# A change to a kernel

A Trainium2 kernel in Tile. Each change is traced through the code before it is run; then its result is given, and at the end why.

## The inputs

From the reference program:

~~~python
D_MODEL = 1024
BATCH = 1
SEQ = 1024
DEPTH = 2
DEC_BATCH = 8
DEC_SEQ = 8
PAST_LEN = 4096
PAGE_SIZE = 128
HEAD_DIM = 64
N_HEADS = 8
N_KV_HEADS = 2
KV_WIDTH = N_KV_HEADS * HEAD_DIM
WINDOW = 128
ATTN_BLOCK = 128
ROPE_THETA = 500000.0
ROPE_DIMS = HEAD_DIM // 4
ATTN_WIDTH = N_HEADS * HEAD_DIM
GMLP_WIDTH = D_MODEL - ATTN_WIDTH
GMLP_GROUPS = 4
GMLP_GW = GMLP_WIDTH // GMLP_GROUPS
CHUNK = 128
MIX_WIDTH = ATTN_WIDTH + GMLP_WIDTH
IN_WIDTH = ATTN_WIDTH + 2 * KV_WIDTH + 2 * GMLP_WIDTH
IN_SPLITS = (ATTN_WIDTH, ATTN_WIDTH + KV_WIDTH, ATTN_WIDTH + 2 * KV_WIDTH,
             ATTN_WIDTH + 2 * KV_WIDTH + GMLP_WIDTH)
D_FF = 2816
CONV_W = 3
EPS = 1e-6
NEG = -1e30
kernel_name = 'hymba_swa_sink_gmlp_convffn_adaln_step'
_drawn_inputs = setup_inputs
def setup_inputs(seed: int = 0) -> dict:
    key = jax.random.key(seed)
    ks = jax.random.split(key, 32)
    f32 = jnp.float32
    nrm = lambda k, shape, s: jax.random.normal(k, shape, f32) * s
    return {
        'x_prompt': nrm(ks[0], (BATCH, SEQ, D_MODEL), 1.0),
        'x_sample': nrm(ks[1], (DEC_BATCH, DEC_SEQ, D_MODEL), 1.0),
        'cache_k': nrm(ks[2], (DEPTH, DEC_BATCH, WINDOW, N_KV_HEADS, HEAD_DIM), 1.0),
        'cache_v': nrm(ks[3], (DEPTH, DEC_BATCH, WINDOW, N_KV_HEADS, HEAD_DIM), 1.0),
        'cache_conv': nrm(ks[4], (DEPTH, DEC_BATCH, CONV_W - 1, 2 * D_FF), 1.0),
        'c_prompt': nrm(ks[5], (BATCH, D_MODEL), 1.0),
        'c_sample': nrm(ks[6], (DEC_BATCH, D_MODEL), 1.0),
        'w_ada': nrm(ks[7], (DEPTH, D_MODEL, 6 * D_MODEL), 0.5 * D_MODEL ** -0.5),
        'b_ada': nrm(ks[8], (DEPTH, 6 * D_MODEL), 0.02),
        'g_attn': 1.0 + nrm(ks[9], (DEPTH, D_MODEL), 0.02),
        'w_in': nrm(ks[10], (DEPTH, D_MODEL, IN_WIDTH), D_MODEL ** -0.5),
        'g_q': 1.0 + nrm(ks[11], (DEPTH, HEAD_DIM), 0.02),
        'g_k': 1.0 + nrm(ks[12], (DEPTH, HEAD_DIM), 0.02),
        'sinks': nrm(ks[13], (DEPTH, N_HEADS), 1.0),
        'ln_g': 1.0 + nrm(ks[14], (DEPTH, GMLP_GROUPS, GMLP_GW), 0.02),
        'ln_b': nrm(ks[15], (DEPTH, GMLP_GROUPS, GMLP_GW), 0.02),
        'w_s': nrm(ks[16], (DEPTH, GMLP_GROUPS, CHUNK, CHUNK), CHUNK ** -0.5),
        'b_s': 1.0 + nrm(ks[17], (DEPTH, GMLP_GROUPS, CHUNK), 0.1),
        'w_out': nrm(ks[18], (DEPTH, MIX_WIDTH, D_MODEL), MIX_WIDTH ** -0.5),
        'g_ffn': 1.0 + nrm(ks[19], (DEPTH, D_MODEL), 0.02),
        'w_ffn_in': nrm(ks[20], (DEPTH, D_MODEL, 2 * D_FF), D_MODEL ** -0.5),
        'conv_w': nrm(ks[21], (DEPTH, CONV_W, 2 * D_FF), CONV_W ** -0.5),
        'conv_b': nrm(ks[22], (DEPTH, 2 * D_FF), 0.02),
        'w_ffn_out': nrm(ks[23], (DEPTH, D_FF, D_MODEL), D_FF ** -0.5),
    }
def setup_inputs(seed=0):
    import zlib
    import numpy as np
    out = dict(_drawn_inputs(seed))
    spreads = {}
    factors = {'g_q': 8.0,
     'g_k': 8.427,
     'sinks': 64.0,
     'ln_g': 8.213,
     'ln_b': 8.169,
     'g_ffn': 2.93,
     'conv_b': 7.014}
    for name, (base, spread) in spreads.items():
        noise = np.random.default_rng([zlib.crc32(name.encode()), seed]).standard_normal(out[name].shape)
        drawn = base * np.exp(spread * noise) if base else spread * noise
        out[name] = __import__('jax').numpy.asarray(drawn.astype(out[name].dtype))
    for name, factor in factors.items():
        out[name] = (out[name] * factor).astype(out[name].dtype)
    return out
~~~

## The kernel

This version passes the check below. Parts that the changes do not touch are left out, as marked.

~~~python
from contextlib import ExitStack
import concourse.bass as bass
import concourse.tile as tile
from concourse import mybir
from concourse._compat import with_exitstack
F32 = mybir.dt.float32
F32R = mybir.dt.float32r
I32 = mybir.dt.int32
AF = mybir.ActivationFunctionType
ALU = mybir.AluOpType
AX = mybir.AxisListType
PSUM = bass.MemoryType.PSUM
DRAM = bass.MemoryType.DRAM
P = 128
D = 1024
KD = D // P
NP = 1024
NSEQ = 8
DT = 8
NS = NSEQ * DT
T = NP + NS
DEPTH = 2
HD = 64
DFF = 2816
NF = DFF // P
NCH = 2 * NF
EPS = 1e-6
NEG = -1e30
MAGIC = float(0x5F3759DF)
THIRDS = ((0, 384), (384, 384), (768, 320))
NT = 9
U_ZV, U_ZU, U_QKV, U_O, U_FI, U_FO = 0, 4, 8, 14, 22, 66
NUNIT = 88
C_ID, C_ONE, C_CUR, C_MCUR, C_MPRV, C_BLK, C_COS, C_SIN = 0, 128, 256, 384, 512, 640, 704, 848
NCST = 992
L_BADA, L_GA, L_GF, L_CW, L_CB, L_GQ, L_GK, L_SINK, L_SINKS = 0, 48, 56, 64, 196, 240, 304, 368, 376
NLC = 380
@with_exitstack
def hybrid_decoder_kernel(
    ctx: ExitStack,
    tc: tile.TileContext,
    x_t, w, w_ada, c_t, cst, lc, ws, ln, bs, cache_k, cache_v, smask, halo,
    y, o_kp, o_vp, o_cp, o_ks, o_vs, o_g, o_cs,
):
    nc = tc.nc
    cp = ctx.enter_context(tc.tile_pool(name="cp", bufs=1))
    wp = ctx.enter_context(tc.tile_pool(name="wp", bufs=1))
    hp = ctx.enter_context(tc.tile_pool(name="hp", bufs=1))
    bp = ctx.enter_context(tc.tile_pool(name="bp", bufs=1))
    sp = ctx.enter_context(tc.tile_pool(name="sp", bufs=2))
    ps = ctx.enter_context(tc.tile_pool(name="ps", bufs=4, space=PSUM))
    dp = ctx.enter_context(tc.tile_pool(name="dp", bufs=1, space=DRAM))
    NB = 18
    def big(shape, dt, nm):
        return bp.tile(shape, dt, tag="b", name=nm, bufs=NB)
    def bank(tag, nm):
        return ps.tile([P, 512], F32, tag=tag, name=nm, bufs=4)
    def after(inst, prev):
        tc.add_manual_dep(
            inst.ins, prev.ins.name,
            mybir.DependencyInfo(mybir.DependencyClass.NoSync, mybir.DependencyReason.DATA),
            reason="issue order")
    cs = cp.tile([P, NCST], F32, name="cs")
    ident = cs[:, C_ID:C_ID + P]
    ones = cs[:, C_ONE:C_ONE + P]
# ... lines 66 to 69 left out
    cact = cp.tile([P, KD, 32], F32, name="cact")
# ... lines 71 to 74 left out
    mods = {}
    def load_lc(l):
        lcs[l] = cp.tile([P, NLC], F32, tag="lc", name=f"lc{l}", bufs=2)
        nc.sync.dma_start(out=lcs[l], in_=lc[l])
        mods[l] = cp.tile([P, 48, 9], F32, tag="mod", name=f"mod{l}", bufs=2)
    def ada(l, q, use_big=False):
        pm = bank("at", f"ada{l}{q}")
        for k in range(KD):
            if use_big:
                raw = big([P, 1024], F32, f"rb{l}{q}{k}")
            else:
                raw = wp.tile([P, 1024], F32, tag="raw", name=f"ra{l}{q}{k}", bufs=2)
            nc.sync.dma_start(out=raw, in_=w_ada[l, q, k])
            for j in range(4):
                nc.tensor.matmul(pm[32 * j:32 * j + 32, :256], lhsT=cact[:, k, :],
                                 rhs=raw[:, 256 * j:256 * j + 256],
                                 start=(k == 0), stop=(k == KD - 1))
        sb = sp.tile([P, 256], F32, tag="adasb", name=f"adasb{l}{q}", bufs=1)
        nc.vector.tensor_copy(sb, pm[:, :256])
        pt = bank("at", f"adat{l}{q}")
        for i in range(2):
            nc.tensor.transpose(pt[:, i * P:(i + 1) * P], sb[:, i * P:(i + 1) * P], ident)
        out = mods[l][:, 8 * q:8 * q + 8, :].rearrange("p (j i) t -> p i j t", i=2)
        src = pt[:, :256].rearrange("p (i j t) -> p i j t", i=2, j=4)[:, :, :, :9]
        b = lcs[l][:, L_BADA + 8 * q:L_BADA + 8 * q + 8].rearrange("p (j i) -> p i j", i=2)
        for i in range(2):
            nc.vector.tensor_tensor(out=out[:, i], in0=src[:, i],
                                    in1=b[:, i].unsqueeze(2).to_broadcast([P, 4, 9]), op=ALU.add)
    def unit(l, u):
        raw = wp.tile([P, 1024], F32, tag="raw", name=f"r{l}_{u}", bufs=2)
        nc.sync.dma_start(out=raw, in_=w[l, u])
        wh = wp.tile([P, 1024], F32R, tag="wh", name=f"wh{l}_{u}", bufs=6)
        wl = wp.tile([P, 1024], F32R, tag="wl", name=f"wl{l}_{u}", bufs=6)
        nc.scalar.activation(out=wh, in_=raw, func=AF.Copy)
        nc.vector.tensor_tensor(out=wl, in0=raw, in1=wh.bitcast(F32), op=ALU.subtract)
        return wh, wl
    def rsq(out, x, n, nm):
        y0 = sp.tile([P, n], F32, tag=f"ry{n}", name=f"ry{nm}", bufs=1)
        t0 = sp.tile([P, n], F32, tag=f"rt{n}", name=f"rt{nm}", bufs=1)
        nc.vector.tensor_scalar(out=y0.bitcast(I32), in0=x.bitcast(I32), scalar1=1, scalar2=None,
                                op0=ALU.logical_shift_right)
        nc.vector.tensor_scalar(out=y0.bitcast(I32), in0=y0.bitcast(I32), scalar1=-1.0, scalar2=MAGIC,
                                op0=ALU.mult, op1=ALU.add)
        for i in range(3):
            nc.vector.tensor_tensor(out=t0, in0=y0, in1=y0, op=ALU.mult)
            nc.vector.scalar_tensor_tensor(out=t0, in0=t0, scalar=-0.5, in1=x, op0=ALU.mult, op1=ALU.mult)
            nc.vector.scalar_tensor_tensor(out=out if i == 2 else y0, in0=t0, scalar=1.5, in1=y0,
                                           op0=ALU.add, op1=ALU.mult)
    def split(h, lo, x):
        nc.scalar.activation(out=h, in_=x, func=AF.Copy)
        nc.vector.tensor_tensor(out=lo, in0=x, in1=h.bitcast(F32), op=ALU.subtract)
    def h_tiles(t, nm):
        n = THIRDS[t][1]
        tag = "2" if t == 2 else ""
        bufs = 1 if t == 2 else 2
        hh = hp.tile([P, KD, n], F32R, tag="hh" + tag, name=f"hh{nm}{t}", bufs=bufs)
        hl = hp.tile([P, KD, n], F32R, tag="hl" + tag, name=f"hl{nm}{t}", bufs=bufs)
        return hh, hl
    def square_add(acc, xm, t, m, nm):
        o, n = THIRDS[t]
        if m == 0:
            nc.scalar.activation(out=acc[:, o:o + n], in_=xm[:, o:o + n], func=AF.Square)
        else:
            sq = sp.tile([P, 384], F32, tag="nsq", name=f"nsq{nm}{t}{m}", bufs=2)
            nc.scalar.activation(out=sq[:, :n], in_=xm[:, o:o + n], func=AF.Square)
            nc.vector.tensor_tensor(out=acc[:, o:o + n], in0=acc[:, o:o + n], in1=sq[:, :n], op=ALU.add)
    def norm(l, t, xs, acc, goff, qsh, qsc, nm):
        o, n = THIRDS[t]
        A = norm_scale(l, goff, qsc, nm) if t == 0 else norm_a[0]
        norm_a[0] = A
        sh = mods[l][:, 8 * qsh:8 * qsh + 8, :]
        pt = bank("at", f"nrm{nm}{t}")
        nj = (n + P - 1) // P
        ms = sp.tile([P, 3], F32, tag="ms", name=f"ms{nm}{t}")
        rr = sp.tile([P, 3], F32, tag="rr", name=f"rr{nm}{t}")
        for j in range(nj):
            m = min(P, n - j * P)
            nc.tensor.matmul(pt[:m, j:j + 1], lhsT=acc[:, o + j * P:o + j * P + m], rhs=ones[:, :1],
                             start=True, stop=True)
        if n < nj * P:
            nc.vector.memset(ms, 1.0)
            nc.vector.tensor_scalar(out=ms[:, :nj - 1], in0=pt[:, :nj - 1], scalar1=1.0 / D, scalar2=EPS,
                                    op0=ALU.mult, op1=ALU.add)
            m = n - (nj - 1) * P
            nc.vector.tensor_scalar(out=ms[:m, nj - 1:nj], in0=pt[:m, nj - 1:nj], scalar1=1.0 / D,
                                    scalar2=EPS, op0=ALU.mult, op1=ALU.add)
        else:
            nc.vector.tensor_scalar(out=ms, in0=pt[:, :nj], scalar1=1.0 / D, scalar2=EPS,
                                    op0=ALU.mult, op1=ALU.add)
        rsq(rr, ms, 3, f"n{nm}{t}")
        rb = bank("at", f"nrb{nm}{t}")
        for j in range(nj):
            m = min(P, n - j * P)
            dg = sp.tile([P, P], F32, tag="dg", name=f"dg{nm}{t}{j}", bufs=2)
            nc.vector.tensor_scalar(out=dg, in0=ident, scalar1=rr[:, j:j + 1], scalar2=None, op0=ALU.mult)
            nc.tensor.matmul(rb[:, j * P:j * P + m], lhsT=ones, rhs=dg[:, :m], start=True, stop=True)
        hh, hl = h_tiles(t, nm)
        np_ = min(n, NP - o)
        for k in range(KD):
            hf = big([P, 384], F32, f"hf{nm}{t}{k}")
            nc.vector.tensor_tensor(out=hf[:, :n], in0=xs[k][:, o:o + n], in1=rb[:, :n], op=ALU.mult)
            nc.vector.tensor_scalar(out=hf[:, :np_], in0=hf[:, :np_], scalar1=A[:, k, :1],
                                    scalar2=sh[:, k, :1], op0=ALU.mult, op1=ALU.add)
            if np_ < n:
                v = hf[:, np_:n].rearrange("p (s i) -> p s i", i=DT)
                nc.vector.tensor_tensor(out=v, in0=v, in1=A[:, k, 1:].unsqueeze(2).to_broadcast([P, NSEQ, DT]),
                                        op=ALU.mult)
                nc.vector.tensor_tensor(out=v, in0=v, in1=sh[:, k, 1:].unsqueeze(2).to_broadcast([P, NSEQ, DT]),
                                        op=ALU.add)
            split(hh[:, k, :], hl[:, k, :], hf[:, :n])
        return hh, hl
    norm_a = [None]
    def norm_scale(l, goff, qsc, nm):
        A = sp.tile([P, KD, 9], F32, tag="A", name=f"A{nm}", bufs=2)
        nc.vector.scalar_tensor_tensor(
            out=A, in0=mods[l][:, 8 * qsc:8 * qsc + 8, :], scalar=1.0,
            in1=lcs[l][:, goff:goff + 8].unsqueeze(2).to_broadcast([P, KD, 9]), op0=ALU.add, op1=ALU.mult)
        return A
    def residual(l, t, xm, pt, q, m, nm):
        o, n = THIRDS[t]
        g = mods[l][:, 8 * q + m, :]
        np_ = min(n, NP - o)
        nc.vector.scalar_tensor_tensor(out=xm[:, o:o + np_], in0=pt[:, :np_], scalar=g[:, :1],
                                       in1=xm[:, o:o + np_], op0=ALU.mult, op1=ALU.add)
        if np_ < n:
            tmp = sp.tile([P, NSEQ, DT], F32, tag="res", name=f"res{nm}{m}")
            nc.vector.tensor_tensor(out=tmp, in0=pt[:, np_:n].rearrange("p (s i) -> p s i", i=DT),
                                    in1=g[:, 1:].unsqueeze(2).to_broadcast([P, NSEQ, DT]), op=ALU.mult)
            xv = xm[:, NP:].rearrange("p (s i) -> p s i", i=DT)
            nc.vector.tensor_tensor(out=xv, in0=xv, in1=tmp, op=ALU.add)
    def mm3(pt, lh, ll, rh, rl, first, last):
        nc.tensor.matmul(pt, lhsT=lh, rhs=rh, start=first, stop=False)
        nc.tensor.matmul(pt, lhsT=lh, rhs=rl, start=False, stop=False)
        nc.tensor.matmul(pt, lhsT=ll, rhs=rh, start=False, stop=last)
    def chunk3(pts, wh, wl, k, rh, rl, first, last, thirds=(0, 1, 2)):
        for lhsT, r, f, e in ((wh, rh, first, False), (wh, rl, False, False), (wl, rh, False, last)):
            for t in thirds:
                n = THIRDS[t][1]
                nc.tensor.matmul(pts[t][:, :n], lhsT=lhsT, rhs=r[t][:, k, :], start=f, stop=e)
    tags = ["mm", "at"]
    load_lc(0)
    xs = []
    for m in range(KD):
        xm = big([P, T], F32, f"x0_{m}")
        nc.sync.dma_start(out=xm, in_=x_t[m])
        xs.append(xm)
    ada(0, 1, True)
    ada(0, 0, True)
    acc = big([P, T], F32, "acc0")
    for t in range(3):
        for m in range(KD):
            square_add(acc, xs[m], t, m, "i")
    for l in range(DEPTH):
        L = lcs[l]
        if l + 1 < DEPTH:
            load_lc(l + 1)
        if l > 0:
            xd = dp.tile([KD, P, T], F32, tag="xd", name=f"xd{l}")
            for m in range(KD):
                nc.sync.dma_start(out=xd[m], in_=xs[m])
            x_src = xd
        else:
            x_src = x_t
        h = [norm(l, t, xs, acc, L_GA, 0, 1, f"a{l}") for t in range(3)]
        HH = [a for a, _ in h]
        HL = [b for _, b in h]
        def htile(j):
            t = min(j // 3, 2)
            o = (960 if j == 8 else j * P) - THIRDS[t][0]
            return t, o
# ... lines 245 to 252 left out
        nc.sync.dma_start(out=lnt, in_=ln[l])
        bst = big([P, 4, P + NS], F32, f"bs{l}")
        nc.sync.dma_start(out=bst, in_=bs[l])
        zb = [big([P, T], F32, f"zb{l}_{g}") for g in range(4)]
        uz = [unit(l, U_ZV + i) for i in range(4)]
        for j in range(NT):
            t, o = htile(j)
            pt = bank("mm", f"zv{l}_{j}")
            for k in range(KD):
                wh = uz[k // 2][0].rearrange("p (k n) -> p k n", k=2)[:, k % 2]
# ... lines 263 to 266 left out
            st = sp.tile([P, 4, 6], F32, tag="bst", name=f"bst{l}_{j}")
            mv = sp.tile([P, 4, 2], F32, tag="bmv", name=f"bmv{l}_{j}")
# ... lines 269 to 271 left out
            vr = sp.tile([P, 4], F32, tag="vr", name=f"vr{l}_{j}")
            rs = sp.tile([P, 4], F32, tag="rs", name=f"rs{l}_{j}")
# ... lines 274 to 288 left out
                                        in1=bst[:, g, :P] if j < 8 else bst[:, g, P:], op=ALU.add)
            if j == 8:
                nc.sync.dma_start(out=o_g[l], in_=gf[64:])
        for g in range(4):
            wh, wl = unit(l, U_ZU + g)
            pts = [bank(tags[g % 2], f"zu{l}_{g}{t}") for t in range(3)]
            for k in range(KD):
                chunk3(pts, wh[:, k * P:(k + 1) * P], wl[:, k * P:(k + 1) * P], k, HH, HL, k == 0, k == KD - 1)
            gu = big([P, T], F32, f"gu{l}_{g}")
            for t, (o, n) in enumerate(THIRDS):
                nc.scalar.activation(out=gu[:, o:o + n], in_=pts[t][:, :n], func=AF.Gelu_apprx_tanh)
                nc.vector.tensor_tensor(out=zb[g][:, o:o + n], in0=zb[g][:, o:o + n], in1=gu[:, o:o + n],
                                        op=ALU.mult)
        if l == 0:
            for q in (2, 3, 4, 5):
                ada(0, q)
        uq = [unit(l, U_QKV + i) for i in range(6)]
        mixs = [None] * 3
        kpair = {}
        kpt = [None]
        va = big([P, 8, P], F32, f"va{l}")
        vt = {j: va[:, j] for j in range(8)}
        ablk = {}
        gqk = (L[:, L_GQ:L_GQ + HD], L[:, L_GK:L_GK + HD])
        def new_pair(b):
            if b % 2 == 0:
                kpt[0] = big([P, 2, 2, 256], F32R, f"kp{l}_{b}")
            kpair[b] = (kpt[0][:, b % 2, 0], kpt[0][:, b % 2, 1])
        new_pair(0)
        for a in kpair[0]:
            nc.vector.memset(a[:, :P].bitcast(F32), 0.0)
        def mix_attn(t):
            o, n = THIRDS[t]
            hh, hl = mixs[t]
            for j in range(3 * t, min(3 * t + 3, NT)):
                a = ablk[j]
                oo = j * P - o
                m = P if j < 8 else NS
                split(hh[:, 0:4, oo:oo + m], hl[:, 0:4, oo:oo + m], a[:, :, :m])
        def mix_gmlp(t):
            o, n = THIRDS[t]
            hh, hl = mixs[t]
            for g in range(4):
                split(hh[:, 4 + g, :], hl[:, 4 + g, :], zb[g][:, o:o + n])
        last = None
        for j in range(NT):
            t, o = htile(j)
            pq = bank("mm", f"q{l}_{j}")
            pk = bank("mm", f"k{l}_{j}")
            for k in range(KD):
# ... lines 339 to 350 left out
            ss = sp.tile([P, 10], F32, tag="ss", name=f"ss{l}_{j}")
            nc.vector.tensor_reduce(out=ss, in_=sq, axis=AX.X, op=ALU.add)
            nc.vector.tensor_scalar(out=ss, in0=ss, scalar1=1.0 / HD, scalar2=EPS, op0=ALU.mult, op1=ALU.add)
            qr = sp.tile([P, 10], F32, tag="qr", name=f"qr{l}_{j}")
# ... lines 355 to 358 left out
                nc.vector.tensor_tensor(out=v, in0=src[:, :(b - a) * HD].rearrange("p (h d) -> p h d", d=HD),
                                        in1=qr[:, a:b].unsqueeze(2).to_broadcast([P, b - a, HD]), op=ALU.mult)
                nc.vector.tensor_tensor(out=v, in0=v, in1=gg.unsqueeze(1).to_broadcast([P, b - a, HD]), op=ALU.mult)
            ta = sp.tile([P, 10, 16], F32, tag="ta", name=f"ta{l}_{j}", bufs=1)
            tb = sp.tile([P, 10, 16], F32, tag="tb", name=f"tb{l}_{j}", bufs=1)
            nc.vector.tensor_tensor(out=ta, in0=qk[:, :, :16],
                                    in1=cos_t[:, j].unsqueeze(1).to_broadcast([P, 10, 16]), op=ALU.mult)
            nc.vector.tensor_tensor(out=tb, in0=qk[:, :, :16],
                                    in1=sin_t[:, j].unsqueeze(1).to_broadcast([P, 10, 16]), op=ALU.mult)
            nc.vector.tensor_tensor(out=qk[:, :, 0:8], in0=ta[:, :, 0:8], in1=tb[:, :, 8:16], op=ALU.subtract)
            nc.vector.tensor_tensor(out=qk[:, :, 8:16], in0=ta[:, :, 8:16], in1=tb[:, :, 0:8], op=ALU.add)
            if j == 8:
                smp = big([P, 512], F32, f"smp{l}")
                vt[j] = smp[:, :P]
            v = vt[j]
            nc.scalar.activation(out=v, in_=pk[:, P:256], func=AF.Copy)
            if j == 7:
                nc.sync.dma_start(out=o_kp[l], in_=qk[:, 8:10])
                nc.sync.dma_start(out=o_vp[l], in_=v)
            if j == 8:
                nc.sync.dma_start(out=o_ks[l], in_=qk[64:, 8:10])
                nc.sync.dma_start(out=o_vs[l], in_=v[64:])
            qf = qk.rearrange("p h d -> p (h d)")
            pkt = bank("at", f"kt{l}_{j}")
            nc.tensor.transpose(pkt[:, :P], qf[:, 512:640], ident)
            pqt = bank("at", f"qt{l}_{j}")
            for c in range(4):
                nc.tensor.transpose(pqt[:, c * P:(c + 1) * P], qf[:, c * P:(c + 1) * P], ident)
            if j < 8:
# ... lines 388 to 414 left out
                mx = sp.tile([P, 8], F32, tag="mx", name=f"mx{l}_{j}")
                nc.vector.tensor_reduce(out=mx, in_=comb, axis=AX.X, op=ALU.max)
                sink = L[:, L_SINK:L_SINK + 8]
                rows, nr, width = comb, 8, P
            else:
                kts = smp[:, P:2 * P]
                nc.scalar.activation(out=kts, in_=pkt[:, :P], func=AF.Copy)
                qsv = smp[:, 2 * P:]
                qts = qsv.rearrange("p (s c i) -> p s c i", s=8, c=4)
                nc.vector.tensor_copy(
                    qts, pqt.rearrange("p (c t) -> p c t", c=4)[:, :, 64:].rearrange("p c (s i) -> p s c i", i=DT))
                sm = big([P, 2, 256], F32, f"sm{l}")
                after(nc.sync.dma_start(out=sm, in_=smask), last)
                ck = big([P, NSEQ, P], F32, f"ck{l}")
                after(nc.sync.dma_start(out=ck, in_=cache_k[l]), last)
                cv_ = big([P, NSEQ, P], F32, f"cv{l}")
                after(nc.sync.dma_start(out=cv_, in_=cache_v[l]), last)
                comb = big([P, 4, 256], F32, f"cb{l}_{j}")
                for g in range(2):
                    r = slice(64 * g, 64 * g + 64)
# ... lines 435 to 445 left out
                mx = sp.tile([P, 4], F32, tag="mx4", name=f"mx{l}_{j}")
# ... lines 447 to 449 left out
            ng = sp.tile([P, nr], F32, tag=f"ng{nr}", name=f"ng{l}_{j}")
            nc.vector.scalar_tensor_tensor(out=ng, in0=mx, scalar=HD ** -0.5, in1=sink, op0=ALU.mult, op1=ALU.max)
            es = sp.tile([P, nr], F32, tag=f"es{nr}", name=f"es{l}_{j}")
# ... lines 453 to 455 left out
            sums = sp.tile([P, nr], F32, tag=f"sums{nr}", name=f"sums{l}_{j}")
# ... lines 457 to 460 left out
            nc.vector.reciprocal(out=sums, in_=sums)
            nc.vector.tensor_tensor(out=rows, in0=rows, in1=sums.unsqueeze(2).to_broadcast([P, nr, width]),
                                    op=ALU.mult)
            if j % 2 == 0:
                abt = big([P, 2, 4, P], F32, f"ab{l}_{j}")
            ab = abt[:, j % 2]
            ablk[j] = ab
            pav = bank("at", f"av{l}_{j}")
            if j < 8:
                for g in range(2):
# ... lines 471 to 481 left out
                    nc.tensor.matmul(pav[r, :], lhsT=vt[j][:, r], rhs=pc[:, 0], start=True, stop=(j == 0))
                    if j > 0:
                        nc.tensor.matmul(pav[r, :], lhsT=vt[j - 1][:, r], rhs=pc[:, 1], start=False, stop=True)
                last = nc.scalar.activation(out=ab, in_=pav.rearrange("p (c q) -> p c q", c=4), func=AF.Copy)
            else:
                for hf in range(2):
                    ptr = bank("at", f"pts{l}_{hf}")
# ... lines 489 to 494 left out
                    for g in range(2):
                        r = slice(64 * g, 64 * g + 64)
                        nc.tensor.matmul(pav[r, P * hf:P * hf + P], lhsT=vt[j][:, r], rhs=pc[:, 2 * g + 1],
                                         start=True, stop=False)
                        for s in range(4):
                            nc.tensor.matmul(pav[r, P * hf + 32 * s:P * hf + 32 * s + 32],
                                             lhsT=cv_[:, 4 * hf + s, r], rhs=pc[:, 2 * g, 32 * s:32 * s + 32],
                                             start=False, stop=(s == 3))
                av = pav[:, :256].rearrange("p (s c i) -> p c s i", c=4, i=DT)
                for c in range(4):
                    last = nc.scalar.activation(out=ab[:, c, :NS].rearrange("p (s i) -> p s i", i=DT), in_=av[:, c],
                                                func=AF.Copy)
            if j % 3 == 2:
                t3 = j // 3
                mixs[t3] = h_tiles(t3, f"m{l}")
                mix_attn(t3)
                mix_gmlp(t3)
        MH = [a for a, _ in mixs]
        ML = [b for _, b in mixs]
        xs = []
        acc = None
        units = []
        def out_m(m, thirds, wh, wl):
            pts = {t: bank(tags[(m + (t if len(thirds) == 1 else 0)) % 2], f"o{l}_{m}{t}") for t in thirds}
            for k in range(KD):
                chunk3(pts, wh[:, k * P:(k + 1) * P], wl[:, k * P:(k + 1) * P], k, MH, ML, k == 0, k == KD - 1,
                       thirds)
            for t in thirds:
                residual(l, t, xs[m], pts[t], 2, m, f"o{l}")
                square_add(acc, xs[m], t, m, f"o{l}")
        acc = big([P, T], F32, f"acco{l}")
        for m in range(KD):
            xm = big([P, T], F32, f"x{l}m{m}")
            after(nc.sync.dma_start(out=xm, in_=x_src[m]), last)
            xs.append(xm)
# ... lines 530 to 534 left out
        for t in range(3):
            for m in range(4, 8):
                out_m(m, (t,), *units[m - 4])
            h.append(norm(l, t, xs, acc, L_GF, 3, 4, f"f{l}"))
        HH = [a for a, _ in h]
        HL = [b for _, b in h]
        hb = big([P, NCH * 18], F32, f"hal{l}")
# ... lines 542 to 545 left out
        prods = {}
        def ffn_in(f):
            res = []
            for i in range(2):
                wh, wl = unit(l, U_FI + 2 * f + i)
                ch = i * NF + f
                pts = [bank(tags[i], f"f{l}_{f}{i}{t}") for t in range(3)]
                for k in range(KD):
                    chunk3(pts, wh[:, k * P:(k + 1) * P], wl[:, k * P:(k + 1) * P], k, HH, HL, k == 0, k == KD - 1)
                raw = big([P, NP], F32, f"hu{l}_{f}{i}")
                rs = sp.tile([P, NSEQ, 2 + DT], F32, tag="hus", name=f"hus{l}_{f}{i}", bufs=2)
                nc.gpsimd.tensor_copy(rs[:, :, :2], hal[i][:, f])
                for t, (o, n) in enumerate(THIRDS):
                    np_ = min(n, NP - o)
                    nc.scalar.activation(out=raw[:, o:o + np_], in_=pts[t][:, :np_], func=AF.Copy)
                    if np_ < n:
                        nc.scalar.activation(out=rs[:, :, 2:], in_=pts[t][:, np_:n].rearrange("p (s i) -> p s i", i=DT),
                                             func=AF.Copy)
                nc.gpsimd.tensor_copy(ncp[:, ch], raw[:, NP - 2:])
                nc.gpsimd.tensor_copy(hal[i][:, f], rs[:, :, DT:])
                a = big([P, T], F32, f"cv{l}_{f}{i}")
                w0, w1, w2 = (L[:, L_CW + j * NCH + ch:L_CW + j * NCH + ch + 1] for j in range(3))
                cb = L[:, L_CB + ch:L_CB + ch + 1]
                asv = a[:, NP:].rearrange("p (s i) -> p s i", i=DT)
                nc.scalar.activation(out=a[:, :NP], in_=raw, func=AF.Identity, scale=w2, bias=cb)
                nc.scalar.activation(out=asv, in_=rs[:, :, 2:], func=AF.Identity, scale=w2, bias=cb)
                for sh, wt in ((1, w1), (2, w0)):
                    nc.vector.scalar_tensor_tensor(out=a[:, sh:NP], in0=raw[:, :NP - sh], scalar=wt,
                                                   in1=a[:, sh:NP], op0=ALU.mult, op1=ALU.add)
                    nc.vector.scalar_tensor_tensor(out=asv, in0=rs[:, :, 2 - sh:2 - sh + DT], scalar=wt, in1=asv,
                                                   op0=ALU.mult, op1=ALU.add)
                if i == 0:
                    nc.scalar.activation(out=a, in_=a, func=AF.Silu)
                res.append(a)
            nc.vector.tensor_tensor(out=res[1], in0=res[0], in1=res[1], op=ALU.mult)
            prods[f] = res[1]
        def ffn_split(f):
            ph = big([P, 1, T], F32R, f"ph{l}_{f}")
            pl = big([P, 1, T], F32R, f"pl{l}_{f}")
            split(ph[:, 0], pl[:, 0], prods[f])
            prods[f] = (ph, pl)
        def ffn_out_m(m, fs, us, thirds):
            pts = {t: bank(tags[(m + (t if len(thirds) == 1 else 0)) % 2], f"y{l}_{fs[0]}{m}{t}") for t in thirds}
            for i, f in enumerate(fs):
                ph, pl = prods[f]
                rh = [ph[:, :, o:o + n] for o, n in THIRDS]
                rl = [pl[:, :, o:o + n] for o, n in THIRDS]
                wh, wl = us[i]
                chunk3(pts, wh[:, m * P:(m + 1) * P], wl[:, m * P:(m + 1) * P], 0, rh, rl, i == 0, i == len(fs) - 1,
                       thirds)
            for t in thirds:
                residual(l, t, xs[m], pts[t], 5, m, f"y{l}{fs[0]}")
        def ffn_out(fs):
            for f in fs:
                ffn_split(f)
            us = [unit(l, U_FO + f) for f in fs]
            for m in range(KD):
                ffn_out_m(m, fs, us, (0, 1, 2))
        for f in range(NF):
            ffn_in(f)
            if f % 2 == 0 and 2 <= f < NF - 1:
                ffn_out((f - 2, f - 1))
            if l + 1 < DEPTH and f >= 4 and f % 2 == 1 and f < 16:
                ada(l + 1, (f - 5) // 2)
        ffn_out((NF - 2,))
        ffn_split(NF - 1)
        us = [unit(l, U_FO + NF - 1)]
        if l + 1 < DEPTH:
            acc = big([P, T], F32, f"accn{l}")
        for t, (o, n) in enumerate(THIRDS):
            for m in range(KD):
                ffn_out_m(m, (NF - 1,), us, (t,))
                if l + 1 < DEPTH:
                    square_add(acc, xs[m], t, m, f"n{l}")
                else:
                    nc.sync.dma_start(out=y[m, :, o:o + n], in_=xs[m][:, o:o + n])
        nc.sync.dma_start(out=o_cp[l], in_=ncp)
        for i in range(2):
            nc.sync.dma_start(out=o_cs[l, i], in_=hal[i])
def _consts(np):
    c = np.zeros((P, NCST), np.float32)
# ... lines 627 to 635 left out
    pos = np.concatenate([np.arange(1024), 4096 + np.tile(np.arange(DT), NSEQ)]).astype(np.float32)
# ... lines 637 to 645 left out
    for hf in range(2):
# ... lines 647 to 651 left out
_OUTS = [
# ... lines 653 to 656 left out
def kernel(**inputs):
# ... lines 658 to 662 left out
    cst, smask = _consts(np)
    def feat(v):
        v = v.reshape(v.shape[:-1] + (v.shape[-1] // P, P))
        return np.moveaxis(v, -1, 0)
    x = np.concatenate([a["x_prompt"].reshape(NP, D), a["x_sample"].reshape(NS, D)], axis=0)
    x_t = x.T.reshape(KD, P, T)
# ... lines 669 to 695 left out
    w_ada = a["w_ada"].reshape(DEPTH, KD, P, 6, 1024).transpose(0, 3, 1, 2, 4)
# ... lines 697 to 710 left out
    ws[..., P:] = np.tile(a["w_s"][:, :, :DT, :DT].transpose(0, 3, 1, 2), (1, P // DT, 1, NSEQ))
    ln = np.stack([a["ln_g"].reshape(DEPTH, 512), a["ln_b"].reshape(DEPTH, 512)], axis=1)
    ln = np.broadcast_to(ln[:, None], (DEPTH, P, 2, 512))
    bs = np.concatenate([a["b_s"], np.tile(a["b_s"][:, :, :DT], (1, 1, NSEQ))], axis=2)
    bs = np.broadcast_to(bs[:, None], (DEPTH, P, 4, P + NS))
    ck = a["cache_k"].reshape(DEPTH, NSEQ, P, P).transpose(0, 3, 1, 2)
    cv = a["cache_v"].reshape(DEPTH, NSEQ, P, P).transpose(0, 2, 1, 3)
# ... lines 718 to 722 left out
    for name, v in ins:
        v = np.ascontiguousarray(v)
        arrays[f"in_{name}"] = v
        args.append(nc.dram_tensor(f"in_{name}", v.shape, mybir.dt.from_np(v.dtype), kind="ExternalInput").ap())
    for name, shape in _OUTS:
        args.append(nc.dram_tensor(f"out_{name}", shape, F32, kind="ExternalOutput").ap())
# ... lines 729 to 745 left out
~~~

## The check

Each version is built for the chip and then run in the instruction-level simulator with its race detector on. The run must end, and the outputs must be finite and agree with the reference within bounds. A version can fail by a data race, a semaphore race, a deadlock, NaN or inf, wrong values, a read of memory that it has not written, or a refusal by the build. The simulator fills memory that was never written with NaN and refuses most reads of bytes that still belong to an earlier tile. Tile gives a tile its slot at its first write; tiles of one tag take their slots in the order in which the code first writes them, while other ready work may be reordered; a deadlock over slots is found when the kernel is built. The race detector takes semaphore waits and drains, with what follows from them, as order. Queue order serves between TensorE's matmuls and transposes, except in the row-tile case below; on another engine it does not order a compute instruction's write after an earlier compute instruction's read, whatever the distance. It also counts as data races, when nothing orders them, two engines on one PSUM bank and 32-partition quadrant, reads included; two matmuls from different row tiles of one tiling mode into one bank and quadrant; and two Pool instructions in which different Q7 cores both read or both write the same 16 partitions, the cores being counted from each operand's start partition. A wait on an engine's compute instruction covers its earlier compute instructions. Most reads of SBUF or PSUM bytes last written under another tensor's name are refused, padding included.

## Change 1, to the kernel above

~~~diff
--- before.py
+++ after.py
@@ -50,7 +50,8 @@
     sp = ctx.enter_context(tc.tile_pool(name="sp", bufs=2))
     ps = ctx.enter_context(tc.tile_pool(name="ps", bufs=4, space=PSUM))
     dp = ctx.enter_context(tc.tile_pool(name="dp", bufs=1, space=DRAM))
-    NB = 18
+    NB = 17
+    NRAW = 2
     def big(shape, dt, nm):
         return bp.tile(shape, dt, tag="b", name=nm, bufs=NB)
     def bank(tag, nm):
@@ -77,18 +78,24 @@
         lcs[l] = cp.tile([P, NLC], F32, tag="lc", name=f"lc{l}", bufs=2)
         nc.sync.dma_start(out=lcs[l], in_=lc[l])
         mods[l] = cp.tile([P, 48, 9], F32, tag="mod", name=f"mod{l}", bufs=2)
-    def ada(l, q, use_big=False):
-        pm = bank("at", f"ada{l}{q}")
-        for k in range(KD):
-            if use_big:
-                raw = big([P, 1024], F32, f"rb{l}{q}{k}")
-            else:
-                raw = wp.tile([P, 1024], F32, tag="raw", name=f"ra{l}{q}{k}", bufs=2)
-            nc.sync.dma_start(out=raw, in_=w_ada[l, q, k])
-            for j in range(4):
-                nc.tensor.matmul(pm[32 * j:32 * j + 32, :256], lhsT=cact[:, k, :],
-                                 rhs=raw[:, 256 * j:256 * j + 256],
-                                 start=(k == 0), stop=(k == KD - 1))
+    ada_ps = {}
+    def ada_load(l, q, k, use_big=False):
+        if use_big:
+            raw = big([P, 1024], F32, f"rb{l}{q}{k}")
+        else:
+            raw = wp.tile([P, 1024], F32, tag=("wh", "wl")[k % 2], name=f"ra{l}{q}{k}", bufs=6)
+        nc.sync.dma_start(out=raw, in_=w_ada[l, q, k])
+        return raw
+    def ada_mm(l, q, k, raw):
+        if k == 0:
+            ada_ps[l, q] = bank("at", f"ada{l}{q}")
+        pm = ada_ps[l, q]
+        for j in range(4):
+            nc.tensor.matmul(pm[32 * j:32 * j + 32, :256], lhsT=cact[:, k, :],
+                             rhs=raw[:, 256 * j:256 * j + 256],
+                             start=(k == 0), stop=(k == KD - 1))
+        if k < KD - 1:
+            return
         sb = sp.tile([P, 256], F32, tag="adasb", name=f"adasb{l}{q}", bufs=1)
         nc.vector.tensor_copy(sb, pm[:, :256])
         pt = bank("at", f"adat{l}{q}")
@@ -100,8 +107,15 @@
         for i in range(2):
             nc.vector.tensor_tensor(out=out[:, i], in0=src[:, i],
                                     in1=b[:, i].unsqueeze(2).to_broadcast([P, 4, 9]), op=ALU.add)
+    def ada(l, n):
+        for _ in range(n):
+            if ada_next[l] < 48:
+                q, k = divmod(ada_next[l], KD)
+                ada_next[l] += 1
+                ada_mm(l, q, k, ada_load(l, q, k))
+    ada_next = [16, 0]
     def unit(l, u):
-        raw = wp.tile([P, 1024], F32, tag="raw", name=f"r{l}_{u}", bufs=2)
+        raw = wp.tile([P, 1024], F32, tag="raw", name=f"r{l}_{u}", bufs=NRAW)
         nc.sync.dma_start(out=raw, in_=w[l, u])
         wh = wp.tile([P, 1024], F32R, tag="wh", name=f"wh{l}_{u}", bufs=6)
         wl = wp.tile([P, 1024], F32R, tag="wl", name=f"wl{l}_{u}", bufs=6)
@@ -130,27 +144,25 @@
         hh = hp.tile([P, KD, n], F32R, tag="hh" + tag, name=f"hh{nm}{t}", bufs=bufs)
         hl = hp.tile([P, KD, n], F32R, tag="hl" + tag, name=f"hl{nm}{t}", bufs=bufs)
         return hh, hl
-    def square_add(acc, xm, t, m, nm):
+    def square_sum(acc, xm, t, m, nm):
         o, n = THIRDS[t]
         if m == 0:
-            nc.scalar.activation(out=acc[:, o:o + n], in_=xm[:, o:o + n], func=AF.Square)
+            acc[t] = sp.tile([P, 384], F32, tag="acc", name=f"acc{nm}{t}", bufs=2)
+            nc.scalar.activation(out=acc[t][:, :n], in_=xm[:, o:o + n], func=AF.Square)
         else:
             sq = sp.tile([P, 384], F32, tag="nsq", name=f"nsq{nm}{t}{m}", bufs=2)
             nc.scalar.activation(out=sq[:, :n], in_=xm[:, o:o + n], func=AF.Square)
-            nc.vector.tensor_tensor(out=acc[:, o:o + n], in0=acc[:, o:o + n], in1=sq[:, :n], op=ALU.add)
-    def norm(l, t, xs, acc, goff, qsh, qsc, nm):
+            nc.gpsimd.tensor_tensor(out=acc[t][:, :n], in0=acc[t][:, :n], in1=sq[:, :n], op=ALU.add)
+    def norm_r(acc, t, nm):
         o, n = THIRDS[t]
-        A = norm_scale(l, goff, qsc, nm) if t == 0 else norm_a[0]
-        norm_a[0] = A
-        sh = mods[l][:, 8 * qsh:8 * qsh + 8, :]
+        nj = (n + P - 1) // P
         pt = bank("at", f"nrm{nm}{t}")
-        nj = (n + P - 1) // P
+        for j in range(nj):
+            m = min(P, n - j * P)
+            nc.tensor.matmul(pt[:m, j:j + 1], lhsT=acc[t][:, j * P:j * P + m], rhs=ones[:, :1],
+                             start=True, stop=True)
         ms = sp.tile([P, 3], F32, tag="ms", name=f"ms{nm}{t}")
         rr = sp.tile([P, 3], F32, tag="rr", name=f"rr{nm}{t}")
-        for j in range(nj):
-            m = min(P, n - j * P)
-            nc.tensor.matmul(pt[:m, j:j + 1], lhsT=acc[:, o + j * P:o + j * P + m], rhs=ones[:, :1],
-                             start=True, stop=True)
         if n < nj * P:
             nc.vector.memset(ms, 1.0)
             nc.vector.tensor_scalar(out=ms[:, :nj - 1], in0=pt[:, :nj - 1], scalar1=1.0 / D, scalar2=EPS,
@@ -165,14 +177,22 @@
         rb = bank("at", f"nrb{nm}{t}")
         for j in range(nj):
             m = min(P, n - j * P)
-            dg = sp.tile([P, P], F32, tag="dg", name=f"dg{nm}{t}{j}", bufs=2)
+            dg = sp.tile([P, P], F32, tag="dg", name=f"dg{nm}{t}{j}", bufs=1)
             nc.vector.tensor_scalar(out=dg, in0=ident, scalar1=rr[:, j:j + 1], scalar2=None, op0=ALU.mult)
             nc.tensor.matmul(rb[:, j * P:j * P + m], lhsT=ones, rhs=dg[:, :m], start=True, stop=True)
+        return rb
+    def norm_x(k, t, xm, rb, nm, own):
+        o, n = THIRDS[t]
+        hf = xm[:, o:o + n] if own else big([P, 384], F32, f"hf{nm}{t}{k}")[:, :n]
+        nc.vector.tensor_tensor(out=hf, in0=xm[:, o:o + n], in1=rb[:, :n], op=ALU.mult)
+        return hf
+    def norm_h(l, t, hfs, A, qsh, nm):
+        o, n = THIRDS[t]
+        sh = mods[l][:, 8 * qsh:8 * qsh + 8, :]
         hh, hl = h_tiles(t, nm)
         np_ = min(n, NP - o)
         for k in range(KD):
-            hf = big([P, 384], F32, f"hf{nm}{t}{k}")
-            nc.vector.tensor_tensor(out=hf[:, :n], in0=xs[k][:, o:o + n], in1=rb[:, :n], op=ALU.mult)
+            hf = hfs[k]()
             nc.vector.tensor_scalar(out=hf[:, :np_], in0=hf[:, :np_], scalar1=A[:, k, :1],
                                     scalar2=sh[:, k, :1], op0=ALU.mult, op1=ALU.add)
             if np_ < n:
@@ -181,9 +201,11 @@
                                         op=ALU.mult)
                 nc.vector.tensor_tensor(out=v, in0=v, in1=sh[:, k, 1:].unsqueeze(2).to_broadcast([P, NSEQ, DT]),
                                         op=ALU.add)
-            split(hh[:, k, :], hl[:, k, :], hf[:, :n])
+            split(hh[:, k, :], hl[:, k, :], hf)
         return hh, hl
-    norm_a = [None]
+    def norm(l, t, xs, acc, A, qsh, nm):
+        rb = norm_r(acc, t, nm)
+        return norm_h(l, t, [lambda k=k: norm_x(k, t, xs[k], rb, nm, False) for k in range(KD)], A, qsh, nm)
     def norm_scale(l, goff, qsc, nm):
         A = sp.tile([P, KD, 9], F32, tag="A", name=f"A{nm}", bufs=2)
         nc.vector.scalar_tensor_tensor(
@@ -213,29 +235,38 @@
                 nc.tensor.matmul(pts[t][:, :n], lhsT=lhsT, rhs=r[t][:, k, :], start=f, stop=e)
     tags = ["mm", "at"]
     load_lc(0)
-    xs = []
-    for m in range(KD):
-        xm = big([P, T], F32, f"x0_{m}")
-        nc.sync.dma_start(out=xm, in_=x_t[m])
-        xs.append(xm)
-    ada(0, 1, True)
-    ada(0, 0, True)
-    acc = big([P, T], F32, "acc0")
+    xs = [big([P, T], F32, f"x0_{m}") for m in range(KD)]
+    def load_x(t):
+        o, n = THIRDS[t]
+        for m in range(KD):
+            nc.sync.dma_start(out=xs[m][:, o:o + n], in_=x_t[m, :, o:o + n])
+    def first_x(t):
+        acc = {}
+        for m in range(KD):
+            square_sum(acc, xs[m], t, m, "i")
+        rb = norm_r(acc, t, "i")
+        for m in range(KD):
+            norm_x(m, t, xs[m], rb, "i", True)
+    load_x(0)
+    first_x(0)
+    uz = [unit(0, U_ZV + i) for i in range(4)]
+    for q in (1, 0):
+        for k in range(KD):
+            ada_mm(0, q, k, ada_load(0, q, k, True))
+    load_x(1)
+    load_x(2)
+    A1 = norm_scale(0, L_GA, 1, "a0")
+    h = []
     for t in range(3):
-        for m in range(KD):
-            square_add(acc, xs[m], t, m, "i")
+        if t > 0:
+            first_x(t)
+        o, n = THIRDS[t]
+        h.append(norm_h(0, t, [lambda k=k: xs[k][:, o:o + n] for k in range(KD)], A1, 0, "a0"))
     for l in range(DEPTH):
         L = lcs[l]
         if l + 1 < DEPTH:
             load_lc(l + 1)
-        if l > 0:
-            xd = dp.tile([KD, P, T], F32, tag="xd", name=f"xd{l}")
-            for m in range(KD):
-                nc.sync.dma_start(out=xd[m], in_=xs[m])
-            x_src = xd
-        else:
-            x_src = x_t
-        h = [norm(l, t, xs, acc, L_GA, 0, 1, f"a{l}") for t in range(3)]
+        x_src = x_t if l == 0 else xd
         HH = [a for a, _ in h]
         HL = [b for _, b in h]
         def htile(j):
@@ -254,7 +285,6 @@
         bst = big([P, 4, P + NS], F32, f"bs{l}")
         nc.sync.dma_start(out=bst, in_=bs[l])
         zb = [big([P, T], F32, f"zb{l}_{g}") for g in range(4)]
-        uz = [unit(l, U_ZV + i) for i in range(4)]
         for j in range(NT):
             t, o = htile(j)
             pt = bank("mm", f"zv{l}_{j}")
@@ -289,6 +319,8 @@
                                         in1=bst[:, g, :P] if j < 8 else bst[:, g, P:], op=ALU.add)
             if j == 8:
                 nc.sync.dma_start(out=o_g[l], in_=gf[64:])
+            elif l == 0:
+                ada(0, 2)
         for g in range(4):
             wh, wl = unit(l, U_ZU + g)
             pts = [bank(tags[g % 2], f"zu{l}_{g}{t}") for t in range(3)]
@@ -299,9 +331,8 @@
                 nc.scalar.activation(out=gu[:, o:o + n], in_=pts[t][:, :n], func=AF.Gelu_apprx_tanh)
                 nc.vector.tensor_tensor(out=zb[g][:, o:o + n], in0=zb[g][:, o:o + n], in1=gu[:, o:o + n],
                                         op=ALU.mult)
-        if l == 0:
-            for q in (2, 3, 4, 5):
-                ada(0, q)
+            if l == 0:
+                ada(0, 2)
         uq = [unit(l, U_QKV + i) for i in range(6)]
         mixs = [None] * 3
         kpair = {}
@@ -330,8 +361,9 @@
             hh, hl = mixs[t]
             for g in range(4):
                 split(hh[:, 4 + g, :], hl[:, 4 + g, :], zb[g][:, o:o + n])
-        last = None
-        for j in range(NT):
+        qks, pks, sfm = {}, {}, {}
+        abt, smp, cvt, lasts = [None], [None], [None], [None]
+        def attn_in(j):
             t, o = htile(j)
             pq = bank("mm", f"q{l}_{j}")
             pk = bank("mm", f"k{l}_{j}")
@@ -368,8 +400,8 @@
             nc.vector.tensor_tensor(out=qk[:, :, 0:8], in0=ta[:, :, 0:8], in1=tb[:, :, 8:16], op=ALU.subtract)
             nc.vector.tensor_tensor(out=qk[:, :, 8:16], in0=ta[:, :, 8:16], in1=tb[:, :, 0:8], op=ALU.add)
             if j == 8:
-                smp = big([P, 512], F32, f"smp{l}")
-                vt[j] = smp[:, :P]
+                smp[0] = big([P, 512], F32, f"smp{l}")
+                vt[j] = smp[0][:, :P]
             v = vt[j]
             nc.scalar.activation(out=v, in_=pk[:, P:256], func=AF.Copy)
             if j == 7:
@@ -378,6 +410,9 @@
             if j == 8:
                 nc.sync.dma_start(out=o_ks[l], in_=qk[64:, 8:10])
                 nc.sync.dma_start(out=o_vs[l], in_=v[64:])
+            qks[j] = qk
+        def attn_scores(j):
+            qk = qks.pop(j)
             qf = qk.rearrange("p h d -> p (h d)")
             pkt = bank("at", f"kt{l}_{j}")
             nc.tensor.transpose(pkt[:, :P], qf[:, 512:640], ident)
@@ -417,18 +452,18 @@
                 sink = L[:, L_SINK:L_SINK + 8]
                 rows, nr, width = comb, 8, P
             else:
-                kts = smp[:, P:2 * P]
+                kts = smp[0][:, P:2 * P]
                 nc.scalar.activation(out=kts, in_=pkt[:, :P], func=AF.Copy)
-                qsv = smp[:, 2 * P:]
+                qsv = smp[0][:, 2 * P:]
                 qts = qsv.rearrange("p (s c i) -> p s c i", s=8, c=4)
                 nc.vector.tensor_copy(
                     qts, pqt.rearrange("p (c t) -> p c t", c=4)[:, :, 64:].rearrange("p c (s i) -> p s c i", i=DT))
                 sm = big([P, 2, 256], F32, f"sm{l}")
-                after(nc.sync.dma_start(out=sm, in_=smask), last)
+                after(nc.sync.dma_start(out=sm, in_=smask), lasts[0])
                 ck = big([P, NSEQ, P], F32, f"ck{l}")
-                after(nc.sync.dma_start(out=ck, in_=cache_k[l]), last)
-                cv_ = big([P, NSEQ, P], F32, f"cv{l}")
-                after(nc.sync.dma_start(out=cv_, in_=cache_v[l]), last)
+                after(nc.sync.dma_start(out=ck, in_=cache_k[l]), lasts[0])
+                cv_ = cvt[0] = big([P, NSEQ, P], F32, f"cv{l}")
+                after(nc.sync.dma_start(out=cv_, in_=cache_v[l]), lasts[0])
                 comb = big([P, 4, 256], F32, f"cb{l}_{j}")
                 for g in range(2):
                     r = slice(64 * g, 64 * g + 64)
@@ -461,9 +496,12 @@
             nc.vector.reciprocal(out=sums, in_=sums)
             nc.vector.tensor_tensor(out=rows, in0=rows, in1=sums.unsqueeze(2).to_broadcast([P, nr, width]),
                                     op=ALU.mult)
+            sfm[j] = comb
+        def attn_out(j):
+            comb = sfm.pop(j)
             if j % 2 == 0:
-                abt = big([P, 2, 4, P], F32, f"ab{l}_{j}")
-            ab = abt[:, j % 2]
+                abt[0] = big([P, 2, 4, P], F32, f"ab{l}_{j}")
+            ab = abt[0][:, j % 2]
             ablk[j] = ab
             pav = bank("at", f"av{l}_{j}")
             if j < 8:
@@ -482,7 +520,7 @@
                     nc.tensor.matmul(pav[r, :], lhsT=vt[j][:, r], rhs=pc[:, 0], start=True, stop=(j == 0))
                     if j > 0:
                         nc.tensor.matmul(pav[r, :], lhsT=vt[j - 1][:, r], rhs=pc[:, 1], start=False, stop=True)
-                last = nc.scalar.activation(out=ab, in_=pav.rearrange("p (c q) -> p c q", c=4), func=AF.Copy)
+                lasts[0] = nc.scalar.activation(out=ab, in_=pav.rearrange("p (c q) -> p c q", c=4), func=AF.Copy)
             else:
                 for hf in range(2):
                     ptr = bank("at", f"pts{l}_{hf}")
@@ -498,17 +536,27 @@
                                          start=True, stop=False)
                         for s in range(4):
                             nc.tensor.matmul(pav[r, P * hf + 32 * s:P * hf + 32 * s + 32],
-                                             lhsT=cv_[:, 4 * hf + s, r], rhs=pc[:, 2 * g, 32 * s:32 * s + 32],
+                                             lhsT=cvt[0][:, 4 * hf + s, r], rhs=pc[:, 2 * g, 32 * s:32 * s + 32],
                                              start=False, stop=(s == 3))
                 av = pav[:, :256].rearrange("p (s c i) -> p c s i", c=4, i=DT)
                 for c in range(4):
-                    last = nc.scalar.activation(out=ab[:, c, :NS].rearrange("p (s i) -> p s i", i=DT), in_=av[:, c],
+                    lasts[0] = nc.scalar.activation(out=ab[:, c, :NS].rearrange("p (s i) -> p s i", i=DT), in_=av[:, c],
                                                 func=AF.Copy)
             if j % 3 == 2:
                 t3 = j // 3
                 mixs[t3] = h_tiles(t3, f"m{l}")
                 mix_attn(t3)
                 mix_gmlp(t3)
+        attn_in(0)
+        attn_in(1)
+        attn_scores(0)
+        for j in range(NT):
+            if j + 2 < NT:
+                attn_in(j + 2)
+            if j + 1 < NT:
+                attn_scores(j + 1)
+            attn_out(j)
+        last = lasts[0]
         MH = [a for a, _ in mixs]
         ML = [b for _, b in mixs]
         xs = []
@@ -521,8 +569,9 @@
                        thirds)
             for t in thirds:
                 residual(l, t, xs[m], pts[t], 2, m, f"o{l}")
-                square_add(acc, xs[m], t, m, f"o{l}")
-        acc = big([P, T], F32, f"acco{l}")
+                square_sum(acc, xs[m], t, m, f"o{l}")
+        acc = {}
+        A2 = norm_scale(l, L_GF, 4, f"f{l}")
         for m in range(KD):
             xm = big([P, T], F32, f"x{l}m{m}")
             after(nc.sync.dma_start(out=xm, in_=x_src[m]), last)
@@ -535,7 +584,7 @@
         for t in range(3):
             for m in range(4, 8):
                 out_m(m, (t,), *units[m - 4])
-            h.append(norm(l, t, xs, acc, L_GF, 3, 4, f"f{l}"))
+            h.append(norm(l, t, xs, acc, A2, 3, f"f{l}"))
         HH = [a for a, _ in h]
         HL = [b for _, b in h]
         hb = big([P, NCH * 18], F32, f"hal{l}")
@@ -578,11 +627,11 @@
                     nc.scalar.activation(out=a, in_=a, func=AF.Silu)
                 res.append(a)
             nc.vector.tensor_tensor(out=res[1], in0=res[0], in1=res[1], op=ALU.mult)
-            prods[f] = res[1]
-        def ffn_split(f):
+            split_prod(f, res[1])
+        def split_prod(f, prod):
             ph = big([P, 1, T], F32R, f"ph{l}_{f}")
             pl = big([P, 1, T], F32R, f"pl{l}_{f}")
-            split(ph[:, 0], pl[:, 0], prods[f])
+            split(ph[:, 0], pl[:, 0], prod)
             prods[f] = (ph, pl)
         def ffn_out_m(m, fs, us, thirds):
             pts = {t: bank(tags[(m + (t if len(thirds) == 1 else 0)) % 2], f"y{l}_{fs[0]}{m}{t}") for t in thirds}
@@ -596,29 +645,36 @@
             for t in thirds:
                 residual(l, t, xs[m], pts[t], 5, m, f"y{l}{fs[0]}")
         def ffn_out(fs):
-            for f in fs:
-                ffn_split(f)
             us = [unit(l, U_FO + f) for f in fs]
             for m in range(KD):
                 ffn_out_m(m, fs, us, (0, 1, 2))
         for f in range(NF):
             ffn_in(f)
-            if f % 2 == 0 and 2 <= f < NF - 1:
+            if l == 0:
+                ada(0, 4)
+            if f % 2 == 0 and 2 <= f < NF - 2:
                 ffn_out((f - 2, f - 1))
-            if l + 1 < DEPTH and f >= 4 and f % 2 == 1 and f < 16:
-                ada(l + 1, (f - 5) // 2)
-        ffn_out((NF - 2,))
-        ffn_split(NF - 1)
-        us = [unit(l, U_FO + NF - 1)]
+            if l == 0 and f >= 2:
+                ada(1, 2 if f < 8 else 3)
+        ffn_out((NF - 4, NF - 3))
+        fs = (NF - 2, NF - 1)
+        us = [unit(l, U_FO + f) for f in fs]
         if l + 1 < DEPTH:
-            acc = big([P, T], F32, f"accn{l}")
+            uz = [unit(l + 1, U_ZV + i) for i in range(4)]
+            xd = dp.tile([KD, P, T], F32, tag="xd", name="xd")
+            A1 = norm_scale(l + 1, L_GA, 1, f"a{l + 1}")
+        h = []
+        acc = {}
         for t, (o, n) in enumerate(THIRDS):
             for m in range(KD):
-                ffn_out_m(m, (NF - 1,), us, (t,))
+                ffn_out_m(m, fs, us, (t,))
                 if l + 1 < DEPTH:
-                    square_add(acc, xs[m], t, m, f"n{l}")
+                    square_sum(acc, xs[m], t, m, f"n{l}")
+                    nc.sync.dma_start(out=xd[m, :, o:o + n], in_=xs[m][:, o:o + n])
                 else:
                     nc.sync.dma_start(out=y[m, :, o:o + n], in_=xs[m][:, o:o + n])
+            if l + 1 < DEPTH:
+                h.append(norm(l + 1, t, xs, acc, A1, 0, f"a{l + 1}"))
         nc.sync.dma_start(out=o_cp[l], in_=ncp)
         for i in range(2):
             nc.sync.dma_start(out=o_cs[l, i], in_=hal[i])
~~~

### Trace

1. Hunks, in order.
- `NB` 18 to 17: tag "b" loses one slot of 4352 bytes per partition.
- `ada` becomes `ada_load`/`ada_mm`. Non-big raws move from tag "raw" (2 slots) to "wh"/"wl" (6 each). The bank `pm` (tag "at") stays open across calls.
- New `ada(l, n)` with `ada_next = [16, 0]`. `NRAW` is still 2.
- `square_sum`: one `acc[t]` tile [P,384] per third, tag "acc", `bufs=2`, add on GpSimd. `norm` is split into `norm_r`, `norm_x`, `norm_h`. "dg" goes to 1 slot.
- Prologue: x loaded per third and normalised in place; `uz` hoisted.
- `xd` and the next layer's norm move to the end of the layer.
- `ada(0, 2)` is spread over the zv and zu loops.
- Attention becomes `attn_in`/`attn_scores`/`attn_out`, pipelined.
- `out_m` calls `square_sum`; `A2` is hoisted.
- `split_prod` moves inside `ffn_in`; the FFN schedule and tail change.

2. Tags "wh"/"wl" in the zv loop, layer 0. `uz` holds 4 of 6 slots in each tag through j=8. Each `ada(0, 2)` takes k even and k odd, so one "wh" and one "wl" tile. Each is written by DMA and read by four matmuls that need only `cact` and `pm`. Two spare slots per tag cover this.

3. Does the open `pm` starve tag "at"? It is held from k=0 to k=7, across four calls. zv loop: counter 16 to 32 over j=0..7, so q=2 and q=3 close there. zu loop: after g=0 the counter is 34 and `ada04` is open. g=1 takes `bank(tags[1])` three times: 1+3=4, which fits. After g=3 the counter is 40 and q=4 closes. No "at" bank is carried into attention.

4. Are the `mods` slices written before they are read? q=1 and q=0 are done in the prologue before `A1` and `norm_h`. q=2 (residual in `out_m`), q=3 and q=4 (`A2`) are done by counter 40. q=5 closes after f=1 (44, then 48), and its first reader is `ffn_out((0, 1))` at f=2. Layer 1: f=2..7 gives 12, f=8..19 gives 36, total 48 at f=19, ahead of `A1` after the loop. Each slice has its writer first.

5. Prologue in place. `first_x(t)` squares `xs[m][:, o:o + n]` and then overwrites it with `x*rb`; `norm_h` scales the same slice. The residual reloads from `x_src = x_t`, so the original x is not lost. `load_x(t)` precedes `first_x(t)` for every t. The three `acci{t}` tiles are each read by `norm_r` before the next is made, so 2 slots serve.

6. The new Pool add. `acc[t]` and `sq` are SBUF fp32 tiles from partition 0, so GpSimd may access them, and each Q7 core keeps its own 16 partitions. Tile orders the Square, the add and the matmul through tile dependencies.

7. Attention pipeline, tag "mm". `attn_in(0)` and `attn_in(1)` take four banks. `pq` and `pk` are read only inside `attn_in`, so `attn_in(2)` gets freed banks. In code order at most two `qk` tiles are live. Their allocation is in lines left out, as is most of the "b" count for this phase with `NB = 17`; no total can be formed. `lasts[0]` at `attn_scores(8)` is set by `attn_out(6)`, an earlier instruction.

8. Tag "acc" in the output projection. The tile is made only at `if m == 0`, and its last reader is `nc.tensor.matmul(pt[:m, j:j + 1], lhsT=acc[t]...)` in `norm_r`. The printed loop is `for t in range(3): for m in range(4, 8): out_m(m, (t,), ...)`, then `norm(l, t, ...)`. It never has m=0. Lines 530 to 534 are left out. The printed loop still needs `acc[t]` in the dictionary for m=4, and `out_m` is the only caller of `square_sum` here. So `square_sum(acc, xs[0], t, 0, ...)` runs for t=0, 1 and 2 before the loop, whatever form those five untouched lines take. Otherwise `acc[t]` is a missing key.

9. Three tiles `acco00`, `acco01`, `acco02` are therefore first written in code before any `norm_r`, with `bufs=2`. The first two take both slots. `acco02` gets a slot only when `acco00` is released, after the matmuls into `nrmf00`. Those need the adds for m=1..7 of third 0.

10. Can third 0 run to its norm while the Square into `acco02` is held back? Ready work may be reordered, but first writes within a tag follow code order. Tag "nsq" has 2 slots. Code order puts the m=1..3 squares of third 2 (`nsqo021`, `nsqo022`, `nsqo023`) before the printed loop, as m=4 adds onto them, and so before `nsqo004`. A tile `nsqo02m` is released only after its Pool add into `acc[2]`, which waits for the first write of `acco02`.
- `nsqo021` takes a slot and cannot be released.
- `nsqo022` takes the other slot and is stuck in the same way.
- `nsqo023` gets no slot, and neither does any later "nsq" tile, `nsqo004` included.

11. The cycle: `acco02` waits on the release of `acco00`. That waits on `norm_r` for t=0, which waits on the add of `nsqo004`. That tile waits on an "nsq" slot, held by tiles whose adds wait on `acco02`. No reordering breaks it, because three third-2 "nsq" tiles stand ahead of `nsqo004` and only two slots exist. The old `acco{l}` was a single [P,T] tile for all thirds and had no such wait.

12. SBUF change per partition: "b" -4352, "dg" -512, "acc" +3072, net -1792 bytes. Space does not refuse the build.

13. FFN, briefly. `ffn_out` runs at f=2..18 for pairs up to (16,17), then (18,19), then `fs` (20,21): all 22 are covered. In layer 0 an open `ada1q` bank plus three "at" banks make 4. Tag "b" after the loop: `xs` 8, `hb` 1, products 18..21 as 8 tiles is 17, but `ffn_in(21)` also needs `raw`, `a` and `res` tiles. At `split_prod(21)`, live tiles are 8+1+6 (18, 19, 20) plus `res[1]`, `ph`, `pl`, which is 18 against 17. `ph20` onward stands ahead of `ffn_out((18, 19))` in code, but that call makes no "b" tile, so reordering could free four slots. This is a possible second deadlock only.

14. Tail: `us` 2 plus `uz` 4 fill the 6 weight slots exactly. `accn{t}` is consumed by `norm` within each t. `xd` is written per third before layer 1 reads it.

15. Weighing. The slot cycle of steps 8 to 11 holds on every schedule and comes in layer 0, ahead of the possible shortage in step 13. A deadlock over slots is found at build, so no race or value fault would be reached. The forecast is a deadlock on tags "acc" and "nsq".

Verdict before the run: it deadlocks (chance of passing: 3 in 100).

### Result

The version deadlocked.

~~~text
DeadlockException: Deadlock detected!
Tile acco02_3454 (needed by I-3455, InstActivation from kernel.py::151) is waiting for a slot of tag 'acc' of pool 'sp' (bufs=2); all of that tag's slots are held by acco00_3445, acco01_3448.
Tile ra050_4565 (needed by I-4566, InstDMACopy from kernel.py::87) is waiting for a slot of tag 'wh' of pool 'wp' (bufs=6); all of that tag's slots are held by wh0_18_3746, wh0_19_3752, wh0_20_3758, wh0_21_3764, wh0_22_4367, wh0_23_4465.
Tile nsqo003_3730 (needed by I-3731, InstActivation from kernel.py::154) is waiting for a slot of tag 'nsq' of pool 'sp' (bufs=2); all of that tag's slots are held by nsqo021_3549, nsqo022_3645.
Tile ra051_4572 (needed by I-4573, InstDMACopy from kernel.py::87) is waiting for a slot of tag 'wl' of pool 'wp' (bufs=6); all of that tag's slots are held by wl0_18_3747, wl0_19_3753, wl0_20_3759, wl0_21_3765, wl0_22_4368, wl0_23_4466.
Tile r0_26_4821 (needed by I-4822, InstDMACopy from kernel.py::119) is waiting for a slot of tag 'raw' of pool 'wp' (bufs=2); all of that tag's slots are held by r0_24_4590, r0_25_4688.
If the tiles on a line above must be live at the same time, raise bufs= for their tag or give some of them another tag.
  line 785, in kernel: with _tile.TileContext(nc) as tc:
~~~

## Trying a fix

Steps 8 to 11 found this fault. The message ties acco02_3454 to the two 'acc' slots of acco00_3445 and acco01_3448, and nsqo003_3730, one tile earlier than step 10's, to the 'nsq' slots of nsqo021_3549 and nsqo022_3645. Three live sums need three slots.

~~~diff
--- before.py
+++ after.py
@@ -148,5 +148,5 @@
         o, n = THIRDS[t]
         if m == 0:
-            acc[t] = sp.tile([P, 384], F32, tag="acc", name=f"acc{nm}{t}", bufs=2)
+            acc[t] = sp.tile([P, 384], F32, tag="acc", name=f"acc{nm}{t}", bufs=3)
             nc.scalar.activation(out=acc[t][:, :n], in_=xm[:, o:o + n], func=AF.Square)
         else:
~~~

With three slots acco02 is written at once, so the third-2 adds run and free 'nsq'; the 'wh', 'wl' and 'raw' waits should clear with them. The slot costs 1536 bytes per partition, leaving the change 256 below the old total. The risk is step 13's 18 tiles against 17 slots of 'b': ffn_out((18, 19)) needs no new 'b' tile and can free four. Later races or wrong values remain possible, yet passing is likelier. Chance of passing: 77 in 100.

The patched version passed the check.

The pass confirms that a third "acc" slot breaks the cycle and that nothing it hid fails the check; the patched version was not run on a chip. The patch cures the fault for the check and adds no order. It gives up 1536 bytes per partition and keeps every other line of the change. `NB = 17` stays, so the feared shortage of "b" did not stop the build.

## Why change 1 failed

The rule is Tile's: a slot is given at the first write and freed after the last access, and first writes within a tag follow code order. The kernel before the change had the same two "nsq" slots. One accumulator tile for all thirds protected them there: once it had its slot, no square's add waited for another.

On a chip. The build stops while the instructions are being ordered, so no program exists and nothing reaches a chip.

The trace in hindsight. Steps 8 to 11 decided it. Step 8 inferred what the left-out lines must do from `acc[t]` being needed at m=4, and the message bears this out. Step 10 named the right holders of "nsq". The first "nsq" tile left without a slot is `nsqo003`. It is one tile before `nsqo004` within third 0 alone, so the words "one tile earlier" in the try do not hold over the whole tag: `out_m` goes over all thirds for each m there, as the numbers in the message agree, and `nsqo013` and `nsqo023` stand between the two. `nsqo023` and `nsqo004` get no slot either, as step 10 says; the cycle already closes at the m=3 add of third 0.

Step 13 counted 18 "b" tiles against 17 slots and allowed that reordering could free four. The patched version passed with `NB = 17`, so that possible second deadlock did not occur. The code agrees with the way out: `ffn_out((18, 19))` makes no "b" tile, and the `unit` calls of `ffn_in(21)`, which stand ahead of its own in "raw", "wh" and "wl", need no "b" slot either. Step 7 left its "b" total open because it rested on left-out lines; the pass shows that 17 slots serve there too.

To carry over. When one accumulator tile is split into a tile per slice under a shared tag, count at every call site how many slices are first written before the first slice's last reader, and compare that with `bufs`. Then check whether scratch tiles feeding the blocked slice use up the slots that the earlier slices need in order to finish.
